# A change to a kernel

A Trainium2 kernel in raw Bass. Each change is traced through the code before it is run; then its result is given, and at the end why.

## The inputs

From the reference program:

~~~python
D_MODEL = 1024
BATCH = 1
SEQ = 256
DEPTH = 2
HEAD_DIM = 64
N_HEADS = D_MODEL // HEAD_DIM
D_MIX = N_HEADS * HEAD_DIM
H_A = N_HEADS // 2
H_B = N_HEADS - H_A
H_C = N_HEADS // 2
H_D = N_HEADS - H_C
D_FF = 256 * ((8 * D_MODEL + 3 * 256 - 1) // (3 * 256))
FFN_RES_WEIGHT = 0.5
Q_BLOCK = 128
MOBA_BLOCK = 256
MOBA_TOPK = 3
MOBA_Q_BLOCK = 64
DILATED_BRANCHES = ((128, 1), (512, 4), (2048, 16))
ROPE_THETA = 10000.0
RMS_EPS = 1e-6
N_EVEN = (DEPTH + 1) // 2
N_ODD = DEPTH // 2
DEPTH_2 = 1
NORM_EPS = 1e-6
PLE_DIM = 256
RW_HEADS = 8
RW_HEAD_DIM = 64
RW_WIDTH = RW_HEADS * RW_HEAD_DIM
RW_DECAY_LORA = 64
RW_ICLR_LORA = 64
RW_GATE_LORA = 128
RW_GN_EPS = 64e-5
RW_COLS = 3 * RW_WIDTH + 2 * RW_DECAY_LORA + 2 * RW_ICLR_LORA + RW_GATE_LORA
MLA_HEADS = 8
MLA_NOPE_DIM = 64
MLA_ROPE_DIM = 32
MLA_V_DIM = 64
MLA_QK_DIM = MLA_NOPE_DIM + MLA_ROPE_DIM
MLA_Q_RANK = 256
MLA_KV_RANK = 128
MLA_COLS = MLA_Q_RANK + MLA_KV_RANK + MLA_ROPE_DIM
N_BRANCHES = 2
def setup_inputs(seed=0):
    out = dict(first_inputs(seed))
    for name, value in second_inputs(seed + 1).items():
        if name != "x":
            out[name + "_2"] = value
    return out
def setup_inputs(seed=0):
    import zlib
    import numpy as np
    out = dict(_drawn_inputs(seed))
    spreads = {}
    factors = {'norm_ffn1': 2.891,
     'g_q_b': 7.936,
     'g_k_b': 8.0,
     'b_f': 3.716,
     'g_q_c': 6.557,
     'g_k_c': 6.888,
     'g_q_d': 8.0,
     'g_k_d': 8.0,
     'norm_ffn2': 3.442,
     'rw_w2_2': 64.0,
     'rw_a0_2': 3.967,
     'rw_k_k_2': 28.072,
     'rw_k_a_2': 8.646,
     'rw_gn_w_2': 26.584,
     'rw_gn_b_2': 64.0,
     'mla_g_qa_2': 8.0,
     'mla_g_kva_2': 5.497,
     'g_ple_2': 63.96,
     'rw_r_k_2': 5.367,
     'g_ffn_2': 8.0,
     'peer_u_2': 2.873}
    for name, (base, spread) in spreads.items():
        noise = np.random.default_rng([zlib.crc32(name.encode()), seed]).standard_normal(out[name].shape)
        drawn = base * np.exp(spread * noise) if base else spread * noise
        out[name] = __import__('jax').numpy.asarray(drawn.astype(out[name].dtype))
    for name, factor in factors.items():
        out[name] = (out[name] * factor).astype(out[name].dtype)
    return out
~~~

## The kernel

This version passes the check below. Parts that the changes do not touch are left out, as marked.

~~~python
from contextlib import ExitStack
import concourse.bass as bass
import numpy as np
from concourse import mybir
F32 = mybir.dt.float32
U32 = mybir.dt.uint32
F32R = mybir.dt.float32r
I32 = mybir.dt.int32
ACT = mybir.ActivationFunctionType
ALU = mybir.AluOpType
AX = mybir.AxisListType
P = 128
T = 256
D = 1024
KC = D // P
HD = 64
# ... lines 17 to 46 left out
def constants():
# ... lines 48 to 52 left out
    row, col = i[:, None], i[None, :]
# ... lines 54 to 94 left out
    put("count", np.tile(np.arange(16)[None, :], (P, 1)))
# ... lines 96 to 108 left out
def build(nc, A, out):
    ctx = ExitStack()
    with ctx:
        sb = lambda name, shape, dt=F32: ctx.enter_context(nc.sbuf_tensor(name + "_sb", shape, dt))
# ... lines 113 to 117 left out
        sq = sb("sq", [P, KC, T])
# ... lines 119 to 130 left out
        bank = [ctx.enter_context(nc.psum_tensor(f"bank{b}", [P, 512], F32)) for b in range(8)]
        def view(at, *shape, dt=None):
            n = int(np.prod(shape))
            assert at + n <= ARENA
            v = arena[:, at : at + n]
            if dt is not None:
                v = v.bitcast(dt)
            names = "abcde"[: len(shape)]
            if len(shape) == 1:
                return v
            return v.rearrange(f"p ({' '.join(names)}) -> p {' '.join(names)}", **{n_: s for n_, s in zip(names[1:], shape[1:])})
        C = lambda name, w, off=0: con[:, CON[name] + off : CON[name] + off + w]
        V = lambda name, c=0: vec[:, VEC[name] + c : VEC[name] + c + 1]
        ident = C("ident", P)
# ... lines 145 to 156 left out
        def S(name):
            if name not in named:
                named[name] = sem(name)
            return named[name]
        SCALE = {0: 0.125, 1: 0.125, 2: 96.0 ** -0.5}
# ... lines 162 to 212 left out
        def take(eng, label):
            b, n = fill_of[label]
            eng.wait_ge(full[b], n)
            return bank[b]
        def give(ins, label):
            ins.then_inc(free[fill_of[label][0]], 1)
# ... lines 219 to 221 left out
        def emptied(eng, label):
            b, n = fill_of[label]
            eng.wait_ge(free[b], n)
# ... lines 225 to 273 left out
        MIX = view(24064, KC, T)
        SQX = {n: view(0 if n in (1, 4) else 22016, KC, T) for n in range(6)}
# ... lines 276 to 279 left out
        MIXT = [view(12064 + 256 * j, 256) for j in range(2)]
# ... lines 281 to 358 left out
        YM = view(7936, 4, T)
# ... lines 360 to 373 left out
        MIXM = [view(18720 + 256 * j, 256) for j in range(2)]
# ... lines 375 to 391 left out
        BKTM = sq[:, :, :].rearrange("p a b -> p (a b)").rearrange("p (j k n) -> p j k n", j=8, k=2)
# ... lines 393 to 399 left out
        HALF = [slice(0, HD), slice(HD, P)]
        SSC = small[:, 16:24]
        REST = small[:, 168:172]
        HALF_MU, REST_MU = small[:, 176:191], small[:, 192:207]
        REF = small[:, 24:40].rearrange("p (a c) -> p a c", c=2)
        XX = [view(26368 + 128 * u, P) for u in range(4)]
# ... lines 406 to 419 stand in the diff
        SCR = view(7168, 2, P)
        TV = view(7424, 2, 16, 16)
        TI = view(7936, 2, 16, 16, dt=U32)
        TIF = view(8448, 2, 16, 16)
        CAND = view(8960, 1, 256)
        CSCR = view(9216, 1, 256)
        BV = view(9472, 2, 8, 16)
# ... lines 427 to 432 left out
        NEGM = view(10592, 16)
        SUMX = view(10608, 16)
        RINV = view(10624, 16)
        EIDX = view(10640, 2, P, dt=U32)
        DOTS = view(10896, 2, P)
        WT = view(11152, 2, P)
        PEX = view(11408, 2, P)
        ND = 8
        DG = [view(11664 + P * j, P) for j in range(ND)]
# ... lines 442 to 462 stand in the diff
        ask_of = lambda h, tb: (h, tb if h < EARLY_HEADS else BOTH)
# ... lines 464 to 471 stand in the diff
        SQT = view(6144, 8, P)
        GATE = view(3072, 8, P)
        QUAD = [slice(0, 4), slice(4, 8)]
        tokens_of = lambda tb: slice(tb * P, (tb + 1) * P)
# ... lines 476 to 562 left out
        for tb in range(2):
# ... lines 564 to 576 left out
        for tb in range(2):
# ... lines 578 to 591 left out
        def _(sp):
            def fetch(k, dst, src, i=0, wait=True):
# ... lines 594 to 596 left out
                sp.dma_start(dst, src).then_inc(slot_loaded[k % RING], 16)
# ... lines 598 to 667 left out
        def _(pe):
            owed = [0]
            owed_pairs = [0]
            def mm(dst, lhsT, rhs, start, stop_, loose=False):
                return pe.matmul(dst, lhsT, rhs, start=start, stop=stop_, skip_group_check=loose)
            def mm3(dst, w_hi, w_lo, x_hi, x_lo, start, stop_, loose=False):
                first = mm(dst, w_hi, x_hi, start, False, loose)
# ... lines 675 to 684 left out
            def norm(n):
                dst = fill_begin(pe, ("ssq", n))
# ... lines 687 to 693 left out
            def ffn(f, n):
                base, base_s = CHUNKS * f, SPLIT0["ffn", f]
                def gate_up(c, i):
# ... lines 697 to 699 left out
                    for j, kind in enumerate(("gate", "up")):
# ... lines 701 to 704 left out
                        cols = slice(s * P, (s + 1) * P)
                        for kk in range(KC):
                            if c == 0 and j == 0:
                                pe.wait_ge(xn_ready, KC * n + kk + 1)
                            first, ins = mm3(b[:, j * T : (j + 1) * T], hi[:, kk, cols], lo[:, kk, cols],
# ... lines 710 to 719 left out
                def down(c, i):
# ... lines 721 to 726 left out
                    for m in range(KC):
                        cols = slice(m * P, (m + 1) * P)
                        first, ins = mm3(bank[m // 2][:, (m % 2) * T : (m % 2 + 1) * T], hi[:, cols], lo[:, cols],
# ... lines 730 to 751 left out
            OUT_EARLY = {0: ((0,), (4, 1), (5, 2)), 1: ((4, 5), (6, 7), (0, 1)), 2: ()}
# ... lines 753 to 759 left out
            def out_early(l, i):
                for kk in OUT_EARLY[l][i]:
                    out_ready(l, kk)
                    for m in range(4, 8):
                        k = at["wo", l] + m // 2
                        first = kk == OUT_EARLY[l][0][0]
# ... lines 766 to 990 left out
            def second_in():
# ... lines 992 to 1002 left out
                def chunks(i):
                    pe.wait_ge(split_ready, SPLIT0["in2", 0] + i + 1)
                    w = [part.rearrange("p (k n) -> p k n", k=KC) for part in (in2_hi(i), in2_lo(i))]
                    for half in range(2):
                        m = 2 * IN2_ORDER[i] + half
                        cols = slice(half * P, (half + 1) * P)
                        b = fill_begin(pe, ("u", m))
                        for kk in range(KC):
                            if i + half == 0:
                                pe.wait_ge(S("x2_ready"), kk + 1)
                            first, ins = mm3(b[:, 0:T], w[0][:, kk, cols], w[1][:, kk, cols], x2h[:, kk, :], xl[:, kk, :],
# ... lines 1014 to 1085 left out
            def lora():
# ... lines 1087 to 1089 left out
                for j, name in enumerate(("lw", "la")):
                    for pair in range(2):
                        b = [fill_begin(pe, (name, d, pair)) for d in range(2)]
                        for half in range(2):
                            cols = slice((2 * pair + half) * P, (2 * pair + half + 1) * P)
# ... lines 1095 to 1141 left out
            def recurrence():
# ... lines 1143 to 1159 left out
                for w, (d, c) in enumerate(WAVES):
# ... lines 1161 to 1172 left out
                    for l in range(7):
                        for u in range(4):
# ... lines 1175 to 1179 left out
                            for e in range(2):
                                cols = HALF[e]
# ... lines 1182 to 1226 left out
                    for u in range(4):
# ... lines 1228 to 1230 left out
                        for e in range(2):
                            cols = HALF[e]
# ... lines 1233 to 1246 left out
                    if w < 2:
                        for u in range(4):
                            emptied(pe, ("bkt", 4 * d + u))
                            b = fill_begin(pe, ("ST", w, u))
                            for e in range(2):
                                ps = slice(64 * e, 64 * e + 64)
                                cols = slice(u * P + e * HD, u * P + (e + 1) * HD)
# ... lines 1254 to 1292 left out
            def norm_block(tb):
                b = fill_begin(pe, ("ssq7", tb))
                for k in range(KC):
                    if k % 4 == 0:
                        pe.wait_ge(S("squares7"), 2 * tb + k // 4 + 1)
                    ins = mm(b[:, 0:P], C("ones", P), SQ7[tb][:, k, :], k == 0, k == KC - 1)
                    if k == 0:
                        release(ins)
                fill_end(ins, ("ssq7", tb))
            def experts():
# ... lines 1303 to 1311 left out
                def query(h, part, c):
                    k = at["wq"] + h
                    if c == 0 and part != 1:
                        have(k)
                    b, cols = fill_begin(pe, ("pq", h, part, c)), span_of(part)
                    for kk in range(KC):
                        if h + c == 0 and part < BOTH:
                            pe.wait_ge(S("xn7_ready"), KC * part + kk + 1)
                        ins = mm(b[:, cols], slot(k, KC, 256)[:, kk, c * P : (c + 1) * P], xn[:, kk, cols], kk == 0, kk == KC - 1)
                        if kk == 0:
                            release(ins)
                    fill_end(ins, ("pq", h, part, c))
                    if c == 1:
                        owed[0] += part > 0
                        scores(h, part)
                def queries(h, part):
                    for c in range(2):
                        query(h, part, c)
                def tokens(tb):
                    for i in range(2):
                        b = fill_begin(pe, ("htok", 2 * tb + i))
                        for k in range(4):
                            ins = pe.transpose(b[:, k * P : (k + 1) * P], xn[:, 4 * i + k, tokens_of(tb)], ident)
                            if i + k == 0:
                                release(ins)
                        fill_end(ins, ("htok", 2 * tb + i))
                def projection(first):
                    k = at["pp"]
                    if first == 0:
                        have(k)
                        pe.wait_ge(S("p_loaded"), 16)
                    for m in range(first, first + 4):
                        b = fill_begin(pe, ("pp", m))
                        for kk in range(2):
                            ins = mm(b[:, 0:T], slot(k, 2, 1024)[:, kk, m * P : (m + 1) * P], PIN[:, kk, :], kk == 0, kk == 1)
                            if m + kk == first:
                                release(ins)
                        fill_end(ins, ("pp", m))
# ... lines 1350 to 1378 stand in the diff
                def square_sums(n, tb):
                    b = fill_begin(pe, ("tsum", n, tb))
                    for k in range(KC):
                        if k % 4 == 0:
# ... lines 1383 to 1416 left out
                        fill_end(ins, ("pg", tb, i))
                pe.wait_ge(S("keys_loaded"), 16)
                queries(0, 0)
                queries(1, 0)
# ... lines 1421 to 1431 stand in the diff
                        back(0)
                    if u == 9:
                        square_sums(8, 0)
                    if u in (11, 12):
# ... lines 1436 to 1446 left out
            norm(6)
# ... lines 1448 to 1452 left out
            norm_block(0)
            experts()
        @block.scalar
        def _(act):
            chain = Chain(act_done)
            act.dma_start(xT[:, :, :], rows(A["xT"])).then_inc(loaded_x, 16)
            act.dma_start(con[:, 0:NFIRST], A["con"][:, 0:NFIRST]).then_inc(loaded_c, 16)
            act.dma_start(vec[:, :], A["vec"]).then_inc(loaded_v, 16)
# ... lines 1461 to 1463 left out
            def high(f, kind, g, i=0):
# ... lines 1465 to 1469 left out
                act.activation(whi(f, kind, g), ring[:, k % RING, :], ACT.Copy).then_inc(hi_ready, 1)
            def high_qkv(l, s):
# ... lines 1472 to 1475 left out
                act.activation(qhi(s), ring[:, k % RING, :], ACT.Copy).then_inc(hi_ready, 1)
            def high_in2(s):
# ... lines 1478 to 1481 left out
                act.activation(in2_hi(s), ring[:, k % RING, :], ACT.Copy).then_inc(hi_ready, 1)
            def norm(n):
# ... lines 1484 to 1489 left out
                if n <= 5:
                    name, c0 = norm_g[n]
                    for m in range(4):
                        residual_done(act, n, [m])
                        for k in (2 * m, 2 * m + 1):
                            act.activation(xh[:, k, :], xT[:, k, :], ACT.Copy, scale=V(name, c0 + k)).then_inc(xh_ready, 1)
                    if n == 0:
                        high(0, "gate", 0)
                for m in range(4):
                    residual_done(act, n, [m])
                    dst = SQX[n] if n <= 5 else sq
                    act.activation(dst[:, 2 * m : 2 * m + 2, :], xT[:, 2 * m : 2 * m + 2, :], ACT.Square).then_inc(sq_ready, 1)
                if n > 5:
                    root(n)
            def root(n):
# ... lines 1505 to 1509 left out
                act.activation(rstd[:, :], std[:, :], ACT.Exp, scale=-0.5).then_inc(S("rstd_ready"), 1)
            def ffn(f, n):
# ... lines 1512 to 1518 left out
                def chunk(c, i=0):
# ... lines 1520 to 1523 left out
                    act.activation(HH[:, c % 2, :], h, ACT.Copy).then_inc(hh_ready, 1)
                    for kind, g in splits_after(c):
                        high(f, kind, g, i)
                    if c == 2 and f == 0:
                        act.dma_start(con[:, NFIRST:NCON], A["con"][:, NFIRST:NCON]).then_inc(S("masks_loaded"), 16)
                        act.dma_start(WF, rows(A["w_in_cd"][0])[:, :, 3 * D : 3 * D + 8]).then_inc(S("wf_loaded"), 16)
                        act.dma_start(small[0:8, 40:41], A["b_f"].rearrange("a n -> n a")).then_inc(S("bf_loaded"), 16)
# ... lines 1531 to 1543 left out
            def soft_exp(l, i):
                for e in range(2):
                    j = (2 * i + e) % 6
                    if l == 2:
                        act.wait_ge(S("max_ready"), 2 * i + e + 1)
                        src, dst = take(act, ("s", l, i, e)), PR2[j]
                        act.activation(dst[:, 0:T], src[:, 0:T], ACT.Exp, bias=NM[:, 2 * j : 2 * j + 1], scale=SCALE[l])
                        give(act.activation(dst[:, T : 2 * T], src[:, T : 2 * T], ACT.Exp, bias=NM[:, 2 * j + 1 : 2 * j + 2],
                                            scale=SCALE[l]), ("s", l, i, e))
                    else:
# ... lines 1554 to 1556 left out
                        act.activation(sm[:, P:384], sm[:, P:384], ACT.Exp, bias=NM[:, 2 * j + 1 : 2 * j + 2],
                                       scale=-1.0).then_inc(S("exp_ready"), 1)
# ... lines 1559 to 1573 left out
            def stick_keep(p):
                zl = [ZL[2 * (p % 2) + e] for e in range(2)]
                for e in range(2):
                    act.wait_ge(S("z_ready"), 2 * p + e + 1)
                    act.activation(zl[e], bank[fill_of["z", 0, p, e][0]][:, 0:384], ACT.Abs).then_inc(S("abs_ready"), 1)
                for e in range(2):
                    act.wait_ge(S("abs_ready"), 2 * p + e + 1)
                    act.activation(zl[e], zl[e], ACT.Exp, scale=-0.125).then_inc(S("zexp_ready"), 1)
                for e in range(2):
                    act.wait_ge(S("zexp_ready"), 2 * p + e + 1)
                    act.activation(zl[e], zl[e], ACT.Ln, bias=C("one", 1)).then_inc(S("ln_ready"), 1)
# ... lines 1585 to 1588 left out
            def layer(l):
# ... lines 1590 to 1595 left out
                if l == 1:
                    act.wait_ge(S("wf_loaded"), 16)
                    act.activation(WFH[:, :, :], WF, ACT.Copy).then_inc(S("wf_high"), 1)
                first, n = 4 * l, len(qk_pairs[l])
# ... lines 1600 to 1642 left out
            def second_in():
# ... lines 1644 to 1678 left out
                act.activation(TMPM[:, 3:5, :], TMPM[:, 3:5, :], ACT.Exp, scale=-0.5).then_inc(S("mrstd_ready"), 1)
# ... lines 1680 to 1699 left out
                for name, to in (("lw", None), ("la", RATE)):
                    for pair in range(2):
                        for d in range(2):
                            b = take(act, (name, d, pair))
                            for half in range(2):
                                j, cols = 4 * d + 2 * pair + half, b[:, half * T : (half + 1) * T]
                                if name == "lw":
                                    ins = act.activation(CF[:, j, :, :], cols.rearrange("p (c t) -> p c t", c=2), ACT.Sigmoid,
                                                         bias=V("rw_w0_2", j))
# ... lines 1709 to 1723 left out
            def latent():
                def key_roots():
# ... lines 1726 to 1729 left out
                    act.activation(KQ, KQ, ACT.Exp, scale=-0.5).then_inc(S("kkrstd_ready"), 1)
                def factors(d):
# ... lines 1732 to 1736 left out
                    for j in range(4 * d, 4 * d + 4):
                        act.activation(KD[:, j, :], RATE[:, j, :], ACT.Identity, bias=REST[:, j % 4 : j % 4 + 1],
                                       scale=V("rw_k_a_2", j % 4)).then_inc(S("factor_ready"), 1)
# ... lines 1740 to 1743 left out
            def recurrence():
# ... lines 1745 to 1747 left out
                for d, (q, q_in, s) in enumerate(((CF, CE, -DECAY), (CE, CF, DECAY))):
                    js = slice(4 * d, 4 * d + 4)
                    act.activation(BT[:, js, :, :], q[:, js, :, :], ACT.Exp, scale=-s).then_inc(S("expd_ready"), 1)
                    act.activation(AR[:, js, :, 0, :], q_in[:, js, :, :], ACT.Exp, scale=s).then_inc(S("expd_ready"), 1)
                    act.activation(AR[:, js, :, 1, :], q[:, js, :, :], ACT.Exp, scale=s).then_inc(S("expd_ready"), 1)
                act.activation(SSC, SSC, ACT.Exp, scale=-DECAY).then_inc(S("carry_ready"), 1)
                act.wait_ge(S("shifted"), 4)
                for hp in range(4):
                    act.activation(sq[:, hp, :], US[:, hp, :], ACT.Copy, scale=V("rw_r_k_2", hp)).then_inc(S("rk_ready"), 1)
# ... lines 1757 to 1761 left out
                for w, (d, c) in enumerate(WAVES):
                    for u in range(4):
                        emptied(act, ("gram", w, u, 0))
                        emptied(act, ("gram", w, u, 1))
                        for ps in HALF:
                            act.activation(NC[u][ps, :, :], M4[u][ps, :, 0, ps], ACT.Copy).then_inc(S("blocks_ready"), 1)
# ... lines 1768 to 1789 left out
                act.activation(sq[:, 0:4, :], YR, ACT.Square).then_inc(S("ysq_ready"), 1)
                for j in range(2):
                    b = take(act, ("gvar", j))
                    give(act.activation(sq[:, 4 + 2 * j : 6 + 2 * j, :].rearrange("p a b -> p (a b)"), b[:, 0:512], ACT.Ln,
                                        bias=eps(1), scale=1.0 / HD), ("gvar", j))
                for j in range(2):
                    emptied(act, ("gvar", j))
                    v = sq[:, 4 + 2 * j : 6 + 2 * j, :]
                    act.activation(v, v, ACT.Exp, scale=-0.5).then_inc(S("grstd_ready"), 1)
                gates([15])
                act.preload_act_table(ACT.Sigmoid)
# ... lines 1801 to 1805 left out
                act.dma_start(PIN, rows(A["pT"])).then_inc(S("p_loaded"), 16)
                act.dma_start(KEYS, A["sub_keys_t"].rearrange("h d k -> d h k")).then_inc(S("keys_loaded"), 16)
            def experts():
                def query_out(h, part, c):
                    cols = span_of(part)
                    b = take(act, ("pq", h, part, c))
                    give(act.activation(QP[:, qp_of(h, part, c), cols], b[:, cols], ACT.Copy), ("pq", h, part, c))
                    if c == 0:
                        return
                    b = take(act, ("sc", h, part))
                    sc = b[:, 0:512].rearrange("p (t c k) -> p t c k", t=2, c=2)
                    for tb in blocks_of(part):
                        ins = act.activation(SC[tb][:, 2 * h : 2 * h + 2, :], sc[:, tb, :, :], ACT.Copy)
                    give(ins, ("sc", h, part))
                def queries_out(h, part):
                    for c in range(2):
                        query_out(h, part, c)
# ... lines 1823 to 1829 stand in the diff
                        act.activation(SQ7[tb][:, QUAD[i], :], xT[:, QUAD[i], tokens_of(tb)], ACT.Square).then_inc(S("squares7"), 1)
                def root7(tb):
                    b = take(act, ("ssq7", tb))
# ... lines 1833 to 1843 stand in the diff
                            emptied(act, ("back", tb, i))
                        else:
                            act.wait_ge(S("tail_x"), 2 * tb + i + 1)
                        act.activation(SQT[:, QUAD[i], :], xT[:, QUAD[i], tokens_of(tb)], ACT.Square).then_inc(S("tail_squares"), 1)
                def root_of(n, tb):
                    act.preload_act_table_set("natural_log_exp_and_others")
                    b = take(act, ("tsum", n, tb))
                    give(act.activation(std[:, tokens_of(tb)], b[:, 0:P], ACT.Ln, bias=eps(0), scale=1.0 / D), ("tsum", n, tb))
                    emptied(act, ("tsum", n, tb))
                    act.activation(rstd[:, tokens_of(tb)], std[:, tokens_of(tb)], ACT.Exp, scale=-0.5).then_inc(S("tail_rstd"), 1)
                def side_gates(tb):
                    act.preload_act_table(ACT.Sigmoid)
                    for i in range(2):
                        b = take(act, ("pg", tb, i))
                        give(act.activation(GATE[:, QUAD[i], :], b[:, 0:512].rearrange("p (a t) -> p a t", a=4), ACT.Sigmoid), ("pg", tb, i))
                act.preload_act_table_set("natural_log_exp_and_others")
                squares7(0)
                root7(0)
                queries_out(0, 0)
# ... lines 1863 to 1912 stand in the diff
                for i in range(2):
                    emptied(act, ("pg", 1, i))
                    act.activation(GATE[:, QUAD[i], :], GATE[:, QUAD[i], :], ACT.Sigmoid).then_inc(S("last_gate"), 1)
                squares(9, 1)
                root_of(9, 1)
            for l in range(2):
                norm(3 * l)
                ffn(2 * l, 3 * l)
                norm(3 * l + 1)
                layer(l)
                norm(3 * l + 2)
                ffn(2 * l + 1, 3 * l + 2)
            norm(6)
# ... lines 1926 to 1930 left out
        def _(dve):
# ... lines 1932 to 1936 left out
            def low(f, kind, g, i=0):
                k = at["ffn", f] + place(kind, g)
                dve.wait_ge(hi_ready, SPLIT0["ffn", f] + place(kind, g) + 1 + 6 * i)
                dve.tensor_tensor(wlo(f, kind, g), ring[:, k % RING, :], whi(f, kind, g), ALU.subtract).then_inc(split_ready, 1)
# ... lines 1941 to 1944 left out
            def norm(n):
# ... lines 1946 to 2031 left out
            def soft_norm(l, i):
                o = take(dve, ("ov", l, i))[:, 0 : 4 * (HD + 1)].rearrange("p (a c) -> p a c", a=4)
                link(dve.reciprocal(RI[i % 2], o[:, :, HD]))
                dst = (MIXM if l == 2 else MIXT)[i % 2].rearrange("p (a c) -> p a c", a=4)
                give(dve.tensor_tensor(dst, o[:, :, 0:HD], RI[i % 2].unsqueeze(2).broadcast_to([P, 4, HD]), ALU.mult), ("ov", l, i))
            def soft_mixed(l, i):
                b = take(dve, ("mt", l, i))
                dst = YM if l == 2 else MIX
# ... lines 2040 to 2064 left out
            def layer(l):
# ... lines 2066 to 2081 left out
                def turn(i):
# ... lines 2083 to 2085 left out
                    table = lambda name: C(name, T).unsqueeze(1).broadcast_to([P, 2, T])
# ... lines 2087 to 2232 left out
            def latent():
# ... lines 2234 to 2246 left out
                def first():
# ... lines 2248 to 2344 left out
            def branches_out():
# ... lines 2346 to 2351 left out
                for m in range(8):
# ... lines 2353 to 2355 left out
                    dve.tensor_tensor(MG[:, m, :], MG[:, m, :], (MTW if m < 5 else MT)[:, m, :], ALU.add).then_inc(S("merged"), 1)
# ... lines 2357 to 2361 left out
            def norm_block(tb):
                name, c0 = norm_g[7]
                dve.wait_ge(S("rstd7_ready"), tb + 1)
                for k in range(KC):
                    dve.scalar_tensor_tensor(out=xn[:, k, tokens_of(tb)], in0=xT[:, k, tokens_of(tb)], scalar=V(name, c0 + k),
                                             in1=rstd[:, tokens_of(tb)], op0=ALU.mult, op1=ALU.mult).then_inc(S("xn7_ready"), 1)
# ... lines 2368 to 2384 left out
            def best_sums(tb, heads):
# ... lines 2386 to 2394 left out
                for half, (op, m) in enumerate(((ALU.logical_shift_right, 4), (ALU.bitwise_and, 15))):
# ... lines 2396 to 2399 left out
                count = C("count", 16).unsqueeze(1).broadcast_to([P, 16, 16])
                for half in range(2):
                    ins = dve.tensor_tensor(EQ[:, half, :, :], BF[:, half, :].unsqueeze(2).broadcast_to([P, 16, 16]), count, ALU.is_equal)
# ... lines 2403 to 2409 left out
            def rows_of(u):
                tb, h = UNITS[u]
                link(dve.scalar_tensor_tensor(out=E0, in0=E0, scalar=float(N_KEYS), in1=E1, op0=ALU.mult, op1=ALU.add))
                dve.tensor_scalar(EIDX[:, tb, 16 * h : 16 * h + 16], E0, float(N_KEYS * N_KEYS - 1), None, ALU.min).then_inc(S("rows_known"), 1)
                dve.tensor_scalar(NEGM[:, u : u + 1], BV[:, tb, h, 0:1], -1.0, None, ALU.mult).then_inc(S("best_known"), 1)
            def experts():
                def best(u):
                    tb, h = UNITS[u]
                    emptied(dve, ("sc", *ask_of(h, tb)))
# ... lines 2419 to 2432 stand in the diff
                        xs = xT[:, QUAD[i], tokens_of(tb)]
                        give(dve.tensor_tensor(xs, xs, b[:, 0:512].rearrange("p (a t) -> p a t", a=4), ALU.add), ("back", tb, i))
                def normed(n, tb):
                    name, c0 = norm_g[n]
                    dve.wait_ge(S("tail_rstd"), tail_step(n, tb) + 1)
                    for k in range(KC):
                        dve.scalar_tensor_tensor(out=xn[:, k, tokens_of(tb)], in0=xT[:, k, tokens_of(tb)], scalar=V(name, c0 + k),
                                                 in1=rstd[:, tokens_of(tb)], op0=ALU.mult, op1=ALU.mult).then_inc(S("tail_xn"), 1)
# ... lines 2441 to 2466 left out
                        dve.tensor_tensor(xs, xs, GATE[:, QUAD[i], :], ALU.add).then_inc(S("tail_x"), 1)
                residual_block(0)
                norm_block(0)
# ... lines 2470 to 2498 stand in the diff
                                best_keys(UNITS[u + 2][0], [UNITS[u + 2][1]])
# ... lines 2500 to 2527 stand in the diff
            for l in range(2):
                ffn(2 * l, 3 * l)
                layer(l)
                ffn(2 * l + 1, 3 * l + 2)
            norm(6)
# ... lines 2533 to 2538 left out
        def _(pool):
# ... lines 2540 to 2565 left out
            pool.dma_start(POS[64:96, :], A["positions"].partition_broadcast(32)).then_inc(S("pos_loaded"), 16)
# ... lines 2567 to 2569 left out
            pool.tensor_tensor(US[:, 4:8, :], US[:, 4:8, :], sq[:, 0:4, :], ALU.mult).then_inc(S("bonus_in_ready"), 1)
            for w, (d, c) in enumerate(WAVES):
                for l in range(6):
# ... lines 2573 to 2579 left out
                    for u in range(4):
# ... lines 2581 to 2588 left out
                            pool.wait_ge(S("blocks_ready"), 8 * w + 2 * u + 2)
                        else:
                            filled(pool, ("W", w, l - 2, u))
# ... lines 2592 to 2623 stand in the diff
    arrays = {}
    take = lambda name: np.ascontiguousarray(np.asarray(inputs[name]))
    arrays["xT"] = np.ascontiguousarray(take("x")[0].T)
    arrays["pT"] = np.ascontiguousarray(take("p_2")[0, 0].T)
# ... lines 2628 to 2638 stand in the diff
    aps = {
        name: nc.dram_tensor(name, a.shape, mybir.dt.from_np(a.dtype), kind="ExternalInput").ap()
        for name, a in arrays.items()
    }
    out = nc.dram_tensor("out", (D, T), F32, kind="ExternalOutput").ap()
    build(nc, aps, out)
    r = run_bass_kernel_spmd(nc, [arrays], core_ids=[0])
    return np.ascontiguousarray(r.results[0]["out"].T)[None]
~~~

## The check

Each version is built for the chip and then run in the instruction-level simulator with its race detector on. The run must end, and the outputs must be finite and agree with the reference within bounds. A version can fail by a data race, a semaphore race, a deadlock, NaN or inf, wrong values, a read of memory that it has not written, or a refusal by the build. The simulator fills memory that was never written with NaN and refuses most reads of bytes that still belong to an earlier tile.

## Change 1, to the kernel above

~~~diff
--- before.py
+++ after.py
@@ -406,14 +406,13 @@
         UU = [view(26880 + 128 * u, P) for u in range(4)]
         ST = view(1024, 8, P)
         LORA = [view(8960, 512), view(9472, 512), view(8448, 512)]
-        MG = view(19856, 8, T)
-        SQ7 = [sq[:, 0:4, :].rearrange("p a b -> p (a b)").rearrange("p (k t) -> p k t", k=KC), view(21904, KC, P)]
+        MG = view(0, 8, T)
+        SQ7 = [sq[:, 0:4, :].rearrange("p a b -> p (a b)").rearrange("p (k t) -> p k t", k=KC), view(0, KC, P)]
         MT = view(12032, 8, T)
         WAVES = [(0, 0), (1, 1), (0, 1), (1, 0)]
         WAVE_GATES = [(6, 7, 8), (9, 10), (11, 12), (13, 14)]
         WAVE_BRANCH = [(0,), (1,), (2,), (3, 4)]
         MTW = view(2048, 5, T)
-        HTOK = view(0, 2, D)
         SC = [view(2048, 16, P), view(4096, 16, P)]
         QP = view(6144, 4, T)
         ACC = [view(6144, D), view(2048, D)]
@@ -442,21 +441,11 @@
         JUNK = [sq[:, 4 * j : 4 * j + 4, :].rearrange("p a b -> p (a b)") for j in range(2)]
         spare = con[:, CON["heads"] : CON["heads"] + 3 * D]
         assert CON["heads"] + 3 * D <= CON["inv"]
-        UROW = [view(12688 + D * j, D) for j in range(7)]
-        VROW = [view(12688 + D * j, D) for j in range(7, 12)] + [spare[:, D * j : D * (j + 1)] for j in range(3)]
-        NU, NV = len(UROW), len(VROW)
+        ROW = [view(12688 + 2 * D * j, 2 * D) for j in range(6)] + [spare[:, 0 : 2 * D]]
+        HTOK = [spare[:, 2 * D : 3 * D], view(D, D)]
+        NR = len(ROW)
         UNITS = [(tb, h) for tb in range(2) for h in range(8)]
-        LAST_V = 248
-        last_home = lambda n: (n - LAST_V + 4) % NU
-        u_rows_of = lambda i: (255 - i) // NU + 1
-        def v_home(n):
-            if LAST_V <= n < 255:
-                i = last_home(n)
-                return UROW[i], S(f"u{i}_loaded"), 16 * (u_rows_of(i) + 1)
-            return VROW[n % NV], S(f"v{n % NV}_loaded"), 16 * (n // NV + 1)
         SQSUM = SCR[:, 0, :]
-        DIAG_OF = lambda n: n if n < 240 else 240 + (n - 240) // 2
-        VSUM = JUNK[0]
         EARLY_HEADS = 3
         BOTH = 2
         ASKED = [(0, 0), (1, 0), (2, 0), (0, 1), (1, 1), (2, 1)] + [(h, BOTH) for h in range(EARLY_HEADS, 8)]
@@ -464,8 +453,12 @@
         blocks_of = lambda part: (0, 1) if part == BOTH else (part,)
         span_of = lambda part: slice(0, T) if part == BOTH else slice(part * P, (part + 1) * P)
         qp_of = lambda h, part, c: 2 * (ASKED.index((h, part)) % 2) + c
-        LATE = {(u, e): ("query", 4 + u, c) for u in range(4) for e, c in ((7, 0), (15, 1))}
-        LATE[4, 15], LATE[5, 15] = ("ple", 0, 0), ("ple", 4, 0)
+        LATE = {(u, e): ("query", 3 + u, BOTH, c) for u in range(1, 5) for e, c in ((7, 0), (15, 1))}
+        LATE[5, 15], LATE[6, 15] = ("ple", 0, 0, 0), ("ple", 4, 0, 0)
+        for j in range(2 * EARLY_HEADS):
+            LATE[0, 2 + j + (j > 4)] = ("query", j // 2, 1, j % 2)
+        LATE[0, 0], LATE[0, 9] = ("norm", 1, 0, 0), ("tokens", 1, 0, 0)
+        LATE[0, 11], LATE[0, 13] = ("query", EARLY_HEADS, BOTH, 0), ("query", EARLY_HEADS, BOTH, 1)
         PIN = view(25216, 2, T)
         KEYS = view(25728, 16, P)
         PLE = view(25728, 8, T)
@@ -1350,29 +1343,30 @@
                     owed[0] += first == 4
                 def weighted_rows(u):
                     tb, h = UNITS[u]
-                    for e in range(0, 16, 2 if u == 15 else 1):
+                    for e in range(16):
                         n = 16 * u + e
-                        q = DIAG_OF(n)
-                        pe.wait_ge(S("diag_ready"), q + 1)
-                        row, landed, count = v_home(n)
-                        pe.wait_ge(landed, count)
+                        pe.wait_ge(S("diag_ready"), n + 1)
                         for half in range(2):
                             b = bank[2 * tb + half]
-                            ins = mm(b[:, :], DG[q % ND], row[:, 512 * half : 512 * half + 512],
-                                     h + e == 0, h == 7 and e == (14 if u == 15 else 15))
+                            ins = mm(b[:, :], DG[n % ND], ROW[n % NR][:, D + 512 * half : D + 512 * half + 512],
+                                     h + e == 0, h == 7 and e == 15)
                             if half == 0:
                                 release(ins)
-                        ins.then_inc(S("v_used"), 1)
+                        ins.then_inc(S("row_used"), 1)
                         if (u, e) in LATE:
-                            kind, m, c = LATE[u, e]
+                            kind, m, part, c = LATE[u, e]
                             if kind == "query":
-                                query(m, BOTH, c)
+                                query(m, part, c)
+                            elif kind == "norm":
+                                norm_block(m)
+                            elif kind == "tokens":
+                                tokens(m)
                             else:
                                 projection(m)
                 def back(tb):
                     for i in range(2):
                         b = fill_begin(pe, ("back", tb, i))
-                        pe.wait_ge(S("sums_out"), 2 * tb + i + 1)
+                        pe.wait_ge(S(f"sums_out{i}"), tb + 1)
                         for m in range(4):
                             ins = pe.transpose(b[:, m * P : (m + 1) * P], ACC[tb][:, (4 * i + m) * P : (4 * i + m + 1) * P], ident)
                         fill_end(ins, ("back", tb, i))
@@ -1421,11 +1415,6 @@
                 tokens(0)
                 out_block(1)
                 queries(2, 0)
-                norm_block(1)
-                for h in range(EARLY_HEADS):
-                    queries(h, 1)
-                tokens(1)
-                queries(EARLY_HEADS, BOTH)
                 for u in range(16):
                     weighted_rows(u)
                     if u == 8:
@@ -1823,7 +1812,7 @@
                 def tokens_out(tb):
                     for i in range(2):
                         b = take(act, ("htok", 2 * tb + i))
-                        give(act.activation(HTOK[:, tb, i * 512 : (i + 1) * 512], b[:, 0:512], ACT.Copy), ("htok", 2 * tb + i))
+                        give(act.activation(HTOK[tb][:, i * 512 : (i + 1) * 512], b[:, 0:512], ACT.Copy), ("htok", 2 * tb + i))
                 def squares7(tb):
                     for i in range(2):
                         emptied(act, ("y", 2, 2 * tb + i))
@@ -1833,11 +1822,11 @@
                     give(act.activation(std[:, tokens_of(tb)], b[:, 0:P], ACT.Ln, bias=eps(0), scale=1.0 / D), ("ssq7", tb))
                     emptied(act, ("ssq7", tb))
                     act.activation(rstd[:, tokens_of(tb)], std[:, tokens_of(tb)], ACT.Exp, scale=-0.5).then_inc(S("rstd7_ready"), 1)
-                def sums_out(tb):
-                    act.wait_ge(S("v_used"), 128 * (tb + 1))
-                    for half in range(2):
+                def sums_out(tb, halves=range(2)):
+                    act.wait_ge(S("row_used"), 128 * (tb + 1))
+                    for half in halves:
                         act.activation(ACC[tb][:, 512 * half : 512 * half + 512], bank[2 * tb + half][:, :],
-                                       ACT.Copy).then_inc(S("sums_out"), 1)
+                                       ACT.Copy).then_inc(S(f"sums_out{half}"), 1)
                 def squares(n, tb):
                     for i in range(2):
                         if n == 8:
@@ -1863,50 +1852,62 @@
                 queries_out(1, 0)
                 tokens_out(0)
                 queries_out(2, 0)
-                squares7(1)
-                root7(1)
-                for h in range(EARLY_HEADS):
-                    queries_out(h, 1)
-                tokens_out(1)
-                queries_out(EARLY_HEADS, BOTH)
-                for u, (tb, h) in enumerate(UNITS):
-                    es = slice(16 * h, 16 * h + 16)
+                def chances(u):
+                    tb, h = UNITS[u]
                     act.preload_act_table(ACT.Exp)
                     act.wait_ge(S("best_known"), u + 1)
-                    act.activation(PEX[:, tb, es], BV[:, tb, h, :], ACT.Exp, bias=NEGM[:, u : u + 1],
+                    act.activation(PEX[:, tb, 16 * h : 16 * h + 16], BV[:, tb, h, :], ACT.Exp, bias=NEGM[:, u : u + 1],
                                    accum_out=SUMX[:, u : u + 1]).then_inc(S("gate_exp_ready"), 1)
                     act.preload_act_table(ACT.Gelu)
-                    act.wait_ge(S("u_used"), 16 * (u + 1))
-                    act.activation(WT[:, tb, es], DOTS[:, tb, es], ACT.Gelu).then_inc(S("gelu_ready"), 1)
-                    act.wait_ge(S("weights_known"), u + 1)
-                    for e in range(0, 16, 2 if u == 15 else 1):
-                        if e == 8:
-                            if u == 8:
-                                sums_out(0)
-                            if u == 10:
-                                root_of(8, 0)
-                            if u == 13:
-                                side_gates(0)
-                            if u == 15:
-                                root_of(9, 0)
-                        if e == 12:
-                            if u == 9:
-                                squares(8, 0)
-                            if u == 14:
-                                squares(9, 0)
+                squares7(1)
+                chances(0)
+                for u, (tb, h) in enumerate(UNITS):
+                    act.wait_ge(S("chances_known"), u + 1)
+                    for e in range(16):
                         n = 16 * u + e
-                        q = DIAG_OF(n)
-                        if q >= ND:
-                            act.wait_ge(S("v_used"), q - ND + 1)
-                        act.activation(DG[q % ND], ident, ACT.Copy, scale=WT[:, tb, 16 * h + e : 16 * h + e + 1]).then_inc(S("diag_ready"), 1)
+                        row = slice(16 * h + e, 16 * h + e + 1)
+                        other = True
+                        if (u, e) == (8, 8):
+                            sums_out(0)
+                        elif (u, e) == (9, 12):
+                            squares(8, 0)
+                        elif (u, e) == (10, 8):
+                            root_of(8, 0)
+                        elif (u, e) == (13, 8):
+                            side_gates(0)
+                        elif (u, e) == (14, 12):
+                            squares(9, 0)
+                        elif (u, e) == (15, 8):
+                            root_of(9, 0)
+                        else:
+                            other = False
+                        if other:
+                            act.preload_act_table(ACT.Gelu)
+                        act.wait_ge(S("u_used"), n + 1)
+                        act.activation(WT[:, tb, row], DOTS[:, tb, row], ACT.Gelu).then_inc(S("gelu_ready"), 1)
+                        act.wait_ge(S("gelu_ready"), n + 1)
+                        act.activation(WT[:, tb, row], WT[:, tb, row], ACT.Copy, scale=PEX[:, tb, row]).then_inc(S("weight_ready"), 1)
+                        act.wait_ge(S("weight_ready"), n + 1)
+                        if n >= ND:
+                            act.wait_ge(S("row_used"), n - ND + 1)
+                        act.activation(DG[n % ND], ident, ACT.Copy, scale=WT[:, tb, row]).then_inc(S("diag_ready"), 1)
                         if (u, e) in LATE:
-                            kind, first, c = LATE[u, e]
+                            kind, first, part, c = LATE[u, e]
                             if kind == "query":
-                                query_out(first, BOTH, c)
+                                query_out(first, part, c)
+                            elif kind == "norm":
+                                act.preload_act_table_set("natural_log_exp_and_others")
+                                root7(first)
+                                act.preload_act_table(ACT.Gelu)
+                            elif kind == "tokens":
+                                tokens_out(first)
                             else:
                                 for m in range(first, first + 4):
                                     b = take(act, ("pp", m))
                                     give(act.activation(PLE[:, m, :], b[:, 0:T], ACT.Copy), ("pp", m))
+                        if e == 12 and u < 15:
+                            chances(u + 1)
+                sums_out(1, [1])
                 squares(8, 1)
                 root_of(8, 1)
                 act.preload_act_table(ACT.Sigmoid)
@@ -2419,14 +2420,12 @@
                     best_keys(tb, [h])
                     best_sums(tb, [h])
                     rows_of(u)
-                def weights(u):
+                def chances(u):
                     tb, h = UNITS[u]
                     es = slice(16 * h, 16 * h + 16)
                     dve.wait_ge(S("gate_exp_ready"), u + 1)
                     link(dve.reciprocal(RINV[:, u : u + 1], SUMX[:, u : u + 1]))
-                    dve.wait_ge(S("gelu_ready"), u + 1)
-                    dve.scalar_tensor_tensor(out=WT[:, tb, es], in0=WT[:, tb, es], scalar=RINV[:, u : u + 1], in1=PEX[:, tb, es],
-                                             op0=ALU.mult, op1=ALU.mult).then_inc(S("weights_known"), 1)
+                    dve.tensor_scalar(PEX[:, tb, es], PEX[:, tb, es], RINV[:, u : u + 1], None, ALU.mult).then_inc(S("chances_known"), 1)
                 def back(tb):
                     for i in range(2):
                         b = take(dve, ("back", tb, i))
@@ -2470,29 +2469,32 @@
                 best(0)
                 best(1)
                 residual_block(1)
+                chances(0)
                 for j in range(2):
                     emptied(dve, ("htok", j))
                 for u, (tb, h) in enumerate(UNITS):
                     for e in range(16):
                         n = 16 * u + e
-                        if n == 3:
+                        if n == 2:
                             norm_block(1)
                         if n == 128:
                             for j in (2, 3):
                                 emptied(dve, ("htok", j))
-                        dve.wait_ge(S(f"u{n % NU}_loaded"), 16 * (n // NU + 1))
+                        dve.wait_ge(S(f"row{n % NR}_loaded"), 16 * (n // NR + 1))
                         if n >= 2:
                             dve.wait_ge(S("u_used"), n - 1)
-                        dve.tensor_tensor_reduce(JUNK[n % 2], UROW[n % NU], HTOK[:, tb, :], 1.0, 0.0, ALU.mult, ALU.add,
+                        dve.tensor_tensor_reduce(JUNK[n % 2], ROW[n % NR][:, 0:D], HTOK[tb], 1.0, 0.0, ALU.mult, ALU.add,
                                                  DOTS[:, tb, 16 * h + e : 16 * h + e + 1]).then_inc(S("u_used"), 1)
-                        if e == 3 and u:
-                            weights(u - 1)
                         if u == 10 and e == 8:
                             back(0)
                         if u == 12 and e == 2:
                             normed(8, 0)
                         if u == 15 and e == 2:
                             side(0)
+                        if u == 15 and e == 12:
+                            normed(9, 0)
+                        if e == 14 and u < 15:
+                            chances(u + 1)
                         if u + 2 < 16:
                             if e == 5:
                                 emptied(dve, ("sc", *ask_of(UNITS[u + 2][1], UNITS[u + 2][0])))
@@ -2500,28 +2502,8 @@
                             if e == 9:
                                 best_sums(UNITS[u + 2][0], [UNITS[u + 2][1]])
                                 rows_of(u + 2)
-                weights(15)
-                normed(9, 0)
-                for e in range(1, 16, 2):
-                    n = 240 + e
-                    w = WT[:, 1, 16 * 7 + e : 16 * 7 + e + 1]
-                    if e == 1:
-                        dve.wait_ge(S("u_used"), 256)
-                        dve.wait_ge(S("weights_known"), 16)
-                    else:
-                        dve.wait_ge(S("v_summed"), e // 2)
-                    row, landed, count = v_home(n)
-                    dve.wait_ge(landed, count)
-                    if e == 1:
-                        dve.tensor_scalar(VSUM, row, w, None, ALU.mult).then_inc(S("v_summed"), 1)
-                    else:
-                        dve.scalar_tensor_tensor(out=VSUM, in0=row, scalar=w, in1=VSUM, op0=ALU.mult, op1=ALU.add)\
-                           .then_inc(S("v_summed"), 1)
-                dve.wait_ge(S("v_summed"), 8)
-                dve.wait_ge(S("v_used"), 248)
-                for half in range(2):
-                    cols = slice(512 * half, 512 * half + 512)
-                    dve.tensor_tensor(ACC[1][:, cols], VSUM[:, cols], bank[2 + half][:, :], ALU.add).then_inc(S("sums_out"), 1)
+                dve.wait_ge(S("row_used"), 256)
+                dve.tensor_copy(ACC[1][:, 0:512], bank[2][:, :]).then_inc(S("sums_out0"), 1)
                 last_back()
                 side(1)
                 normed(9, 1)
@@ -2592,32 +2574,15 @@
                             if l == 2:
                                 emptied(pool, ("W", w, 0, u))
                         pool.tensor_tensor(LV[u][l % 2], NC[u], mask, ALU.mult).then_inc(S("level_ready"), 1)
-            def rows_in(u, e, table, row, used, loaded):
-                tb, h = UNITS[u]
-                n = 16 * u + e
-                dst, landed = row[n % len(row)], S(f"{loaded}{n % len(row)}_loaded")
-                if table == "peer_v_2" and n >= LAST_V:
-                    dst, landed, _ = v_home(n)
-                    if n < 255:
-                        i = last_home(n)
-                        pool.wait_ge(S("u_used"), NU * (u_rows_of(i) - 1) + i + 1)
-                    else:
-                        pool.wait_ge(S("v_summed"), 4)
-                elif n >= len(row):
-                    pool.wait_ge(S(used), n - len(row) + 1)
-                pool.indirect_dma_start(out=dst, out_offset=None, in_=A[table][0],
-                                        in_offset=bass.IndirectOffsetOnAxis(ap=EIDX[:, tb, 16 * h + e : 16 * h + e + 1], axis=0))\
-                    .then_inc(landed, 16)
-            for u in range(17):
-                if u == 1:
-                    emptied(pool, ("ssq7", 1))
-                if u < 16:
-                    pool.wait_ge(S("rows_known"), u + 1)
+            for u, (tb, h) in enumerate(UNITS):
+                pool.wait_ge(S("rows_known"), u + 1)
                 for e in range(16):
-                    if u < 16:
-                        rows_in(u, e, "peer_u_2", UROW, "u_used", "u")
-                    if u:
-                        rows_in(u - 1, e, "peer_v_2", VROW, "v_used", "v")
+                    n = 16 * u + e
+                    if n >= NR:
+                        pool.wait_ge(S("row_used"), n - NR + 1)
+                    pool.indirect_dma_start(out=ROW[n % NR], out_offset=None, in_=A["peer_uv_2"],
+                                            in_offset=bass.IndirectOffsetOnAxis(ap=EIDX[:, tb, 16 * h + e : 16 * h + e + 1], axis=0))\
+                        .then_inc(S(f"row{n % NR}_loaded"), 16)
 def kernel(**inputs):
     import concourse.bacc as bacc
     from concourse.bass_utils import run_bass_kernel_spmd
@@ -2628,11 +2593,12 @@
     arrays["positions"] = take("positions_2")[0]
     keys = take("peer_sub_keys_2")[0].reshape(16, N_KEYS, P)
     arrays["sub_keys_t"] = np.ascontiguousarray(keys.transpose(0, 2, 1))
+    arrays["peer_uv_2"] = np.concatenate([take("peer_u_2")[0], take("peer_v_2")[0]], 1)
     arrays["con"] = constants()
     arrays["vec"] = pack_vectors(inputs)
     for name in ("ffn1_w_gate", "ffn1_w_up", "ffn1_w_down", "ffn2_w_gate", "ffn2_w_up", "ffn2_w_down", "w_in_ab",
                  "w_in_cd", "b_f", "w_out", "w_in_2", "rw_w2_2", "rw_a2_2", "rw_g2_2", "mla_w_qup_2", "mla_w_kvup_2",
-                 "w_br_rwkv_2", "w_br_mla_2", "w_out_2", "peer_w_q_2", "peer_u_2", "peer_v_2", "w_ple_gate_2",
+                 "w_br_rwkv_2", "w_br_mla_2", "w_out_2", "peer_w_q_2", "w_ple_gate_2",
                  "w_ple_proj_2"):
         arrays[name] = take(name)
     nc = bacc.Bacc("TRN2", target_bir_lowering=False, num_devices=1)
~~~

### Trace

1. The hunks in order.
- Views: `MG` moves to arena 0..2047, `SQ7[1]` to 0..1023, and `HTOK` becomes a list (`spare[:, 2D:3D]` and arena 1024..2047). `UROW`/`VROW` become `ROW`, 7 slots of 2048 words: six at 12688..24975 and one at `spare[:, 0:2D]`.
- `LATE` gains a part field and takes over norm_block(1), the part-1 queries, tokens(1) and head 3.
- PE: one diagonal per row, `row_used` replaces `v_used`, `sums_out` splits into two semaphores, and the five early calls go.
- ACT: `sums_out` takes halves. The loop becomes per row: Gelu, Copy with scale `PEX`, diagonal. `chances` is new.
- DVE: `weights` becomes `chances`, the reduce reads `ROW`, `normed(9, 0)` moves into the loop, and the last-unit sum is dropped for one tensor_copy.
- Pool: one gather per row, waiting on `row_used`.
- Host: `peer_uv_2` is the concatenation of u and v.

2. Views. Is `MG` still being read when `SQ7[1]` is written at 0? `squares7` does `emptied(act, ("y", 2, 2 * tb + i))`, so the out matmuls that read `MG` are complete by then. `HTOK[1]` follows at row 9, later still. `SQ7[1]` ends at 1024, where `HTOK[1]` begins. Who used 0..2047 before the merge is only partly printed (`SQX[1]` and `SQX[4]` at 0..2047, `ST` at 1024..2047), and the rest stands in left-out lines.

3. Rows. Does one semaphore protect both halves of a slot? The pool waits `row_used >= n - 6` before loading n. PE row k waits `diag_ready >= k + 1`, and ACT issues that diagonal after `act.wait_ge(S("u_used"), n + 1)`. The DVE read of 0:D is therefore finished before the matmul that releases the slot. For n = 7 the wait is 1, which is row 0's release. The slot semaphore gets 16 per load, and DVE waits 16 * (n // 7 + 1). Both uses are covered. The gather row has 2D columns, as has `peer_uv_2`.

This also couples the engines. With R rows released, rows up to n = R + 6 can be loaded and no further.

4. First rows. ACT: `squares7(1)`, then `chances(0)`, which needs `best_known` 1 from DVE's `best(0)`, issued before `residual_block(1)`. DVE: `chances(0)` needs `gate_exp_ready` 1. Rows 0 and 1 are then reduced, and at n = 2 `norm_block(1)` waits `rstd7_ready` 2. PE at (0,0) runs norm_block(1) after row 0, and ACT at (0,0) runs root7(1) after diagonal 0, which needs only `u_used` 1. That wait is met.

PE's query(0,1,0) stands at row 2, and its `xn7_ready` counts come from DVE at n = 2, before the reduce of row 2. Nothing circular is there.

5. Fill order. Old PE order was ssq7 1, three part-1 queries, htok 2 and 3, head 3, then heads 4..7 and ple. `LATE` gives e = 0; 2,3,4,5,6,8; 9; 11,13; then u = 1..4 for heads 4..7, and ple at (5,15) and (6,15). The relative order is kept. The moved fills now run while banks 0 and 1 accumulate, and their bank numbers are in left-out lines, so nothing is claimed about them.

6. Score supply. DVE at (1,5) needs sc of head 3, which PE makes at (0,13). At (2,5) it needs head 4, made at (1,15). At (5,5) it needs head 7, made at (4,15). Each comes at least five rows earlier.

7. Softmax chain, a middle trip. DVE at (u, 14) calls `chances(u + 1)`, which waits `gate_exp_ready` u + 2. ACT increments that in `chances(u + 1)` at (u, 12), after finishing row 16u + 12. At u = 3, ACT needs `u_used` 61, reached after DVE's e = 12. DVE may then stand at row 62 until ACT is through row 60, and with the row coupling of step 3 DVE can no longer run a unit ahead of ACT. Any ACT wait on a later DVE step must be compared in row numbers.

8. Special steps on ACT, tested that way.
- (8,8), n = 136: `sums_out(0)` waits `row_used` 128. PE has diagonals 0..135, so this is met. It increments `sums_out0` and `sums_out1` to 1.
- PE's `back(0)` waits those at 1, and the printed loop places it among the steps between units, before the u == 9 one. It has what it needs.
- (9,12), n = 156: `squares(8, 0)`. With n == 8 the body is `emptied(act, ("back", tb, i))`, that is, `free[b]` must reach the count of fill ("back", 0, i). The give for it is DVE's `give(dve.tensor_tensor(xs, xs, ...), ("back", tb, i))` in DVE's `back`.

When does DVE do that? `if u == 10 and e == 8: back(0)`, after the reduce of row 168.

9. Can DVE reach row 168 while ACT stands at 156? ACT's `squares` comes before row 156's `u_used` wait, Gelu and diagonal, and before `chances(10)`, which is the `e == 12` line at the bottom of the same trip. So `gate_exp_ready` stays at 10. DVE at (9,14), n = 158, calls `chances(10)` and waits `gate_exp_ready` 11. It stops there, ten rows short.

The second chain agrees: `diag_ready` stays at 156, so PE releases at most 156 rows, and the pool can load only up to row 162. Row 168 needs `row_used` 162.

The cycle is: ACT waits for DVE's `back(0)`, and DVE waits for ACT's `chances(10)`. Nobody else increments either semaphore for these counts.

10. Did the old code avoid this by its structure? There ACT at u = 9 had only waited `u_used` 160. DVE's u rows were released by `u_used` alone, and at (10,3) `weights(9)` needed `gelu_ready` 10, given before ACT's e loop. DVE could reach row 168 while ACT waited at (9,12). The removed decoupling is exactly what the wait relied on.

11. Remaining places, briefly. `weight_ready` and `gelu_ready` waits order ACT's own read-after-write on `WT`. In the tail, `sums_out0` reaches 2 by DVE's copy and `sums_out1` by ACT, one source per count, reading banks 2 and 3 after `row_used` 256. The copy into `ACC[1]` is fp32 from one PSUM input. These come after row 156 and are not reached.

12. Weighing. The only open doubts before row 156 are the bank numbers of the moved fills and the earlier tenants of 0..2047, both wholly or partly in left-out lines. The circle at ACT row 156 and DVE row 158 holds on every schedule, because each engine meets its own waits in program order. The forecast is a hang: the run stops with ACT in `squares(8, 0)` and DVE in `chances(10)`.

Verdict before the run: it deadlocks (chance of passing: 3 in 100).

### Result

The version deadlocked.

~~~text
DeadlockException: Deadlock detected!
simulate(): machine quiescent with 44 timeline(s) still parked — deadlock:
  core 0 I-13235: parked on SemWait { wait: SyncWait { sync_type: semaphore, id: 130, ant_name: Some("bank4_free"), wait_mode: sem_ge_imm, wait_value: Some(92), wait_reg: None }, receive_overhead_ns: 8 }
  core 0 I-17064: parked on SemWait { wait: SyncWait { sync_type: semaphore, id: 210, ant_name: Some("gate_exp_ready"), wait_mode: sem_ge_imm, wait_value: Some(11), wait_reg: None }, receive_overhead_ns: 7 }
  core 0 I-18625: parked on SemWait { wait: SyncWait { sync_type: semaphore, id: 175, ant_name: Some("row_used"), wait_mode: sem_ge_imm, wait_value: Some(157), wait_reg: None }, receive_overhead_ns: 8 }
  core 0 I-497: parked on SemWait { wait: SyncWait { sync_type: semaphore, id: 143, ant_name: Some("tail_xn"), wait_mode: sem_ge_imm, wait_value: Some(10), wait_reg: None }, receive_overhead_ns: 0 }
[cut]
~~~

## Trying a fix

Steps 8 and 9 found it: `bank4_free` 92 is likely `squares(8, 0)`'s wait, `gate_exp_ready` 11 is `chances(10)`, and `row_used` 157 is the pool before row 163. The same slip: `squares(9, 0)` at row 236 needs `side(0)` from row 242, behind `chances(15)` at row 238.

~~~diff
--- before.py
+++ after.py
@@ -2486,9 +2486,9 @@
                         dve.tensor_tensor_reduce(JUNK[n % 2], ROW[n % NR][:, 0:D], HTOK[tb], 1.0, 0.0, ALU.mult, ALU.add,
                                                  DOTS[:, tb, 16 * h + e : 16 * h + e + 1]).then_inc(S("u_used"), 1)
-                        if u == 10 and e == 8:
+                        if u == 9 and e == 8:
                             back(0)
                         if u == 12 and e == 2:
                             normed(8, 0)
-                        if u == 15 and e == 2:
+                        if u == 14 and e == 2:
                             side(0)
                         if u == 15 and e == 12:
~~~

DVE's `back(0)` at row 152 needs only PE's `back(0)` after row 143, and ACT asks for it at row 156. `side(0)` at row 226 follows ACT's gates at row 216 and precedes row 236. DVE order and all counts stay. PE's stops keep `row_used` high enough for row 194. The risk is a fault in the tail, never reached so far, or a wait in left-out lines. Chance of passing: 76 in 100.

The patched version passed the check.

The pass confirms both moves together; no run tested the `side(0)` hunk alone, and the patched version was not run on a chip. The patch cures the fault. It gives up slack: DVE takes `back(0)` 9 rows after row 143, not 25. "DVE order and all counts stay" is too wide: `back(0)` now precedes `best_sums` of unit 11 and `chances(10)`, and `side(0)` precedes `chances(15)`; the `chances` order is what opens the two circles. The `side(0)` cause and the row 194 claim rest partly on left-out lines.

## Why change 1 failed

Each engine meets its waits in program order, so a wait must not need a step that stands behind another wait which the blocked engine feeds only from lines after the wait it is blocked in. That rule is from the code.

In the passing kernel `back(0)` stood at row 168 too. There `weights(9)` at (10, 3) needed only counts that ACT gave before its unit 9 diagonals, so DVE could pass it.

The Trainium skill's hang page lists unsatisfiable waits as a hang cause, so a chip would hang too (not run).

The trace in hindsight. The forecast was right. Steps 8 and 9 decided it, and their 156, 158, 168, 162 and `gate_exp_ready` 11 recount correctly.

Step 2 closes on too little: "are complete by then". For i = 0 the wait names only ("y", 2, 2); the later fill is covered because `queries_out(2, 0)` precedes `squares7(1)` and PE issues `queries(2, 0)` after `out_block(1)`, whose body is left out.

Step 4 is false in "needs only `u_used` 1": ACT first waits `chances_known` 1, which DVE gives before its row loop.

Step 10's "had only waited `u_used` 160" leaves out `weights_known` 10, which the old ACT also waited for before its unit 9 diagonals and which `weights(9)` gave at (10, 3). Its "by `u_used` alone" names the slot's own wait only, since the old Pool also issued the v gathers, which wait on `v_used`, between the u gathers.

Step 11 overlooked the row 236, 238 and 242 circle. Its "These come after row 156" holds for the tail only: the `gelu_ready` and `weight_ready` waits stand in every row's trip from row 0. Step 1's "five early calls" are five removed lines with four call sites, which make six calls. Steps 2 and 5 left doubts on left-out tenants and banks; the failing run settles neither beyond its stop, while the patched version's pass speaks for the simulator only. Step 12's "The only open doubts" misses one more: the Pool no longer waits `emptied(pool, ("ssq7", 1))`, and gathers now land above 19856 from row 3 on and in `spare` at row 6, whose earlier tenants stand partly in left-out lines.

To carry over. When a wait, or the increment that feeds it, is moved inside a per-row loop, write the row number of every wait and its increment on both engines. Then check that no engine, before it gives what the other engine's blocked call needs, must pass a wait fed only by lines behind that call.
